# A change to a kernel

A Trainium2 kernel in raw Bass. Each change is traced through the code before it is run; then its result is given, and at the end why.

## The inputs

From the reference program:

~~~python
D_MODEL = 2048
BATCH = 1
SEQ = 256
DEPTH = 1
D_MIX = D_MODEL
D_RWKV = D_MIX // 2
RWKV_HEAD = 64
RWKV_HEADS = D_RWKV // RWKV_HEAD
D_POOL = D_MIX - D_RWKV
POOL_WINDOWS = (2, 4, 8, 16)
N_POOL_GROUPS = len(POOL_WINDOWS)
POOL_GROUP = D_POOL // N_POOL_GROUPS
DECAY_LORA = max(32, int(round(1.8 * D_RWKV ** 0.5 / 32)) * 32)
AAA_LORA = max(32, int(round(1.8 * D_RWKV ** 0.5 / 32)) * 32)
GATE_LORA = max(32, int(round(0.6 * D_RWKV ** 0.8 / 32)) * 32)
RWKV_SPLITS = (D_RWKV, 2 * D_RWKV, 3 * D_RWKV, 3 * D_RWKV + DECAY_LORA, 3 * D_RWKV + DECAY_LORA + AAA_LORA)
N_RWKV_COLS = 3 * D_RWKV + DECAY_LORA + AAA_LORA + GATE_LORA
D_IN = N_RWKV_COLS + D_POOL
D_FF = ((8 * D_MODEL // 3 + 255) // 256) * 256
CONV_WIDTH = 3
N_MOD = 6
RMS_EPS = 1e-6
GN_EPS = 64e-5
L2_EPS = 1e-12
ROPE_THETA = 500000.0
NORM_EPS = 1e-6
BLOCK = 128
MAX_POS_OFFSET = 1024
MLA_HEADS = D_MODEL // 128
MLA_NOPE = 128
MLA_ROPE = 64
MLA_V = 128
MLA_QK = MLA_NOPE + MLA_ROPE
def setup_inputs(seed=0):
    out = dict(first_inputs(seed))
    for name, value in second_inputs(seed + 1).items():
        if name != "x":
            out[name + "_2"] = value
    return out
def setup_inputs(seed=0):
    import zlib
    import numpy as np
    out = dict(_drawn_inputs(seed))
    spreads = {}
    factors = {'b_ada': 3.097,
     'w2': 2.704,
     'a0': 4.572,
     'ln_x_w': 4.393,
     'ln_x_b': 8.0,
     'pool_b': 8.0,
     'conv_b': 8.0,
     'g_pre_2': 4.044,
     'g_post_2': 5.399,
     'g_kv_2': 8.0}
    for name, (base, spread) in spreads.items():
        noise = np.random.default_rng([zlib.crc32(name.encode()), seed]).standard_normal(out[name].shape)
        drawn = base * np.exp(spread * noise) if base else spread * noise
        out[name] = jnp.asarray(drawn.astype(out[name].dtype))
    for name, factor in factors.items():
        out[name] = (out[name] * factor).astype(out[name].dtype)
    return out
~~~

## The kernel

This version passes the check below. Parts that the changes do not touch are left out, as marked.

~~~python
from contextlib import ExitStack
import concourse.bass as bass
from concourse import mybir
F32 = mybir.dt.float32
F32R = mybir.dt.float32r
I32 = mybir.dt.int32
ACT = mybir.ActivationFunctionType
ALU = mybir.AluOpType
AX = mybir.AxisListType
P = 128
T = 256
D = 2048
# ... lines 13 to 33 left out
    def up(self, name, k=1):
        self.n[name] = self.n.get(name, 0) + k
        return self.n[name]
    def at(self, name):
        return self.n.get(name, 0)
SLOTS = 4
UNIT, SLOT_OF, SLOT_BEFORE, WIDE, LANDED = {}, [], [], [], []
def lay_units():
    keys = [("in", q, c) for q in range(4) for c in range(3)] + [("rkv", k) for k in range(24)]
    first = len(keys)
    keys += [("w_out", k) for k in range(16)]
    for i in range(12):
        up = [("up", i, k) for k in range(8)] if i < 11 else []
        down = [("down", i - 1, s) for s in range(4)] if i else []
        keys += up + down
    keys += [("kv", k) for k in range(5)]
    keys += ATTENTION + [("gl", k) for k in range(1, 16)]
    keys += DILATED + [("w_o", k) for k in range(16)]
    last, landed = {}, [0] * (SLOTS + 2)
    for n, key in enumerate(keys):
        if n < 12:
            slot = (0, 1, 4, 5)[n % 4]
        else:
            slot = (n - 9 if n < first else n - first) % SLOTS
        UNIT[key] = n
        SLOT_OF.append(slot)
        SLOT_BEFORE.append(last.get(slot))
        WIDE.append(4 * (416, 512, 384)[key[2]] if key[0] == "in" else {("kv", 4): 1024}.get(key, 2048))
        landed[slot] += 32 if key[-1] == "qr" else 16
        LANDED.append(landed[slot])
        last[slot] = n
    return first, len(keys)
def dilated_units():
    keys = []
    for i in range(8):
        if i % 4 == 0:
            keys += [("dv", i // 4, g, q) for g in range(3) for q in range(4)]
        keys += [("dil", i, n) for n in range(7)]
    keys += [("glz", k) for k in range(4)]
    for k in range(8):
        keys += [("dproj", k)] + [("glz", 2 * k + 4 + m) for m in range(2) if k < 6]
    return keys
DILATED = dilated_units()
DIL_AT = {key: p for p, key in enumerate(DILATED)}
SCORES_AT = {DIL_AT["dil", i, 6]: i for i in range(8)}
TURNED_AT = {p + 2: i for p, i in SCORES_AT.items()}
MIXED_AT = {p + 3: i for p, i in SCORES_AT.items()}
def attention_units():
    keys = []
    for half in range(2):
        for i in range(4):
            keys += [("mla", half, i, w) for w in ("qr", "q0", "q1", "kvb", "z0", "z1")]
        keys += [("proj", half, k) for k in range(8)]
    keys.remove(("mla", 1, 0, "qr"))
    keys.insert(keys.index(("proj", 0, 0)), ("mla", 1, 0, "qr"))
# ... lines 89 to 94 stand in the diff
    ctx = ExitStack()
    with ctx:
        ctx.enter_context(nc.sbuf_tensor("arena", [P, (229344 - 16512) // 4 - 8], F32))
        def at(name, kb, shape, dt=F32):
            return nc.alloc_sbuf_tensor_at(name, shape, dt, offset=BASE + int(kb * KB))
        def sem(name):
            return ctx.enter_context(nc.semaphore(name))
        def sems(name, n):
            return [sem(f"{name}{k}") for k in range(n)]
        W0 = 96
        xT = at("xT", 0, [P, DT, T])
        PLACE = (48, 64, 16, 32, W0 + 56, W0 + 32)
        ring = [at(f"ring{s}", PLACE[s], [P, 2048]) for s in range(SLOTS + 2)]
        WL = [at(f"w_low{s}", PLACE[s], [P, 2048], F32R) for s in range(SLOTS + 2)]
        WH = [at(f"w_high{s}", PLACE[s] + 8, [P, 2048], F32R) for s in range(SLOTS + 2)]
        AD = [at(f"ada{k}", 16 + 8 * k, [P, 2048]) for k in range(4)]
        AF = [at(f"adf{k}", W0 + 72 + 8 * k, [P, 2048]) for k in range(2)]
        con = at("con", 80, [P, C_WKV])
        par = at("par", 89, [P, N_PAR])
        mod = at("mod", 92.5, [P, 9 * DT])
        cact = at("cact", 93.25, [P, 32])
        small = at("small", 93.5, [P, 64])
        eps = at("eps", 93.75, [P, 4])
        pc = at("pc", 94, [P, RT, 4])
        gs = at("gs", 94.25, [P, DT])
        post = at("post", 94.75, [P, T], I32)
        ACTS = at("acts", W0, [P, DT, 2, T], F32R)
        AH, AL = ACTS[:, :, 0, :], ACTS[:, :, 1, :]
        rkv = at("rkv", W0 + 32, [P, 24, T])
        aa = at("aa", W0 + 56, [P, RT, T])
        gg = at("gg", W0 + 64, [P, RT, T])
        sg = at("sg", W0 + 72, [P, RT, T])
        yp = at("yp", W0 + 88, [P, RT, T])
        zp = at("zp", W0 + 88, [P, RT, T])
        w2a2 = at("w2a2", W0 + 96, [P, 1024])
        g2a = at("g2a", W0 + 100, [P, 1024])
        g2b = at("g2b", W0 + 104, [P, 1024])
        pwt = at("pwt", W0 + 48, [P, 4, 2, T])
        tw = at("tw", W0 + 80, [P, T])
        ta = at("ta", W0 + 81, [P, T])
        tg = at("tg", W0 + 82, [P, T])
        tg2 = at("tg2", W0 + 83, [P, T])
        raws = at("raws", 0, [P, 11, 288])
        raw = [at(f"raw{b}", W0 + 108 + 1.125 * b, [P, 272]) for b in range(2)]
        dsh = at("dsh", W0 + 110.25, [P, T])
        pa = [at(f"pa{b}", 12.375 + 1.0625 * b, [P, 272]) for b in range(2)]
        ztmp = at("ztmp", 14.5, [P, T])
# ... lines 142 to 165 left out
        S = [at(f"S{g}", W0 + 12 + 2 * g, [P, RT, CH]) for g in range(2)]
# ... lines 167 to 183 left out
        cva = [at(f"cva{b}", W0 + 61 + b, [P, T]) for b in range(4)]
        sil = at("sil", W0 + 66, [P, T])
        hfu = at("hfu", W0 + 67, [P, T])
# ... lines 187 to 231 left out
        bank = [ctx.enter_context(nc.psum_tensor(f"bank{b}", [P, 512], F32)) for b in range(8)]
# ... lines 233 to 255 left out
        x_free = {b: sem(f"x_free{b}") for b in (4, 5, 7)}
# ... lines 257 to 264 left out
        raw_free = sem("raw_free")
# ... lines 266 to 268 left out
        dve_seq = sem("dve_seq")
        act_to_dve = sem("act_to_dve")
        dve_to_act = sem("dve_to_act")
# ... lines 272 to 293 left out
        XB = (4, 5, 7)
# ... lines 295 to 302 left out
        freed = {}
# ... lines 304 to 346 left out
        def _(sp):
# ... lines 348 to 410 left out
            for k in range(2, 24):
# ... lines 412 to 416 left out
                elif k in (8, 9, 11, 12, 14, 15, 17, 18, 20, 21, 23):
# ... lines 418 to 440 left out
            def downs(i, ss):
                for s in ss:
                    load(("down", i, s), w_down[i * 512:i * 512 + 512, 512 * s:512 * s + 512], kt=4, cols=512)
# ... lines 444 to 477 left out
            for key in ATTENTION + [("gl", k) for k in range(1, 16)]:
# ... lines 479 to 491 left out
                elif w == "qr":
# ... lines 493 to 500 left out
                elif w[0] == "q":
# ... lines 502 to 506 left out
            for key in DILATED:
# ... lines 508 to 511 left out
                elif key[0] == "dil":
# ... lines 513 to 515 left out
                elif key[0] == "glz":
# ... lines 517 to 529 left out
        def _(pool):
# ... lines 531 to 533 left out
            def after(ins):
                ins.then_inc(pool_seq, 1)
                pool.wait_ge(pool_seq, B.up("pool_seq"))
            def summed(o, src, n, first=0):
                for j in range(n):
# ... lines 539 to 541 left out
                    elif j:
# ... lines 543 to 561 left out
            for t, (block, _) in enumerate(FIRST_TURNS):
                for eighth in range(8):
                    pool.wait_ge(f_landed[k % 2], 16 * (k // 2 + 1))
                    for j in range(2):
                        w = AE[k % 2][:, 512 * j:512 * j + 512]
                        col = cact[:, DT * block + 2 * eighth + j:DT * block + 2 * eighth + j + 1]
                        if eighth == j == 0:
                            ins = pool.tensor_scalar(acc_e[t][:, :], w, col, None, ALU.mult)
                        else:
                            after(pool.tensor_scalar(prod_e[:, :], w, col, None, ALU.mult))
                            ins = pool.tensor_tensor(acc_e[t][:, :], prod_e[:, :], acc_e[t][:, :], ALU.add)
                        if j == 0:
                            after(ins)
                    k += 1
                    ins.then_inc(f_free, 1)
# ... lines 577 to 627 left out
        def _(pe):
            B = Book()
            def x_bank(b):
                pe.wait_ge(x_free[b], B.up(f"x_free{b}"))
                return bank[b]
# ... lines 633 to 659 left out
            def begin(n, b):
                pe.wait_ge(low_done, n + 1)
                pe.wait_ge(bank_free[b], B.up(f"bank_free{b}"))
                freed[n] = B.at(f"bank_free{b}") + 1
# ... lines 664 to 669 left out
            def std(key, b, cols=P):
# ... lines 671 to 673 left out
                freed[n] = B.at(f"bank_free{b}") + 1
# ... lines 675 to 683 left out
            def paired(key, b, cols=P):
# ... lines 685 to 687 left out
                freed[n] = B.at(f"bank_free{b}") + 1
# ... lines 689 to 740 left out
            def rms_sum(src, n, from_bank=None):
                o = x_bank(4)
# ... lines 743 to 750 left out
            def in_units(q, c):
# ... lines 752 to 754 left out
                if q == 0:
                    for b in ((0, 1), (2, 3), (5, 7))[c]:
                        if b < 4:
                            pe.wait_ge(bank_free[b], B.up(f"bank_free{b}"))
                        else:
                            x_bank(b)
# ... lines 761 to 785 left out
            def second_stage():
# ... lines 787 to 789 left out
                for j in range(RT):
                    o = x_bank(XB[n % 3])
# ... lines 792 to 795 left out
                for j in range(0, RT, 2):
                    o = x_bank(XB[n % 3])
# ... lines 798 to 803 left out
            def pooled(groups):
                for g in groups:
                    o = x_bank(XB[g % 3])
# ... lines 807 to 826 left out
            for k in range(24):
                if k == 1:
                    second_stage()
                elif k == 8:
# ... lines 831 to 833 left out
                elif k == 10:
                    pe.wait_ge(zp_ready, 8)
                    pooled((3,))
                elif k == 18:
                    o = x_bank(5)
                    pe.wait_ge(act_to_pe, B.up("act_to_pe"))
                    x_done(token_sums(o, kksq))
                elif k == 20:
                    pe.wait_ge(norms_ready, B.up("norms_ready"))
                    for g in range(3):
                        x_done(spread(x_bank(XB[g]), g))
# ... lines 845 to 848 left out
            for b in XB:
# ... lines 850 to 987 left out
                                 False, True))
                    mod_piece()
                    if n == 0:
                        ada(*acc_e)
            for k in ("S", "Y"):
                in_sbuf(1, k, 1)
            pe.wait_ge(dve_to_pe, B.up("dve_to_pe", 4))
            block_sums("mean", lambda k: rkv[:, 16 + 2 * k:18 + 2 * k, :])
            for p in range(2):
                mod_piece()
            o = k_bank("var")
            for k in range(4):
                pe.wait_ge(act_to_pe, B.up("act_to_pe"))
                mm = token_sums(o, tmp1, (2 * k, 2 * k + 1))
            k_done(mm)
            mod_piece()
            pe.wait_ge(norms_ready, B.up("norms_ready"))
            for k in range(4):
                k_done(spread(k_bank("varb", k), k))
            for p in range(5):
                mod_piece()
            pe.wait_ge(high_done, UNIT["w_out", 0] + 1)
            pe.wait_ge(bank_free[0], B.up("bank_free0"))
            freed[UNIT["w_out", 0]] = B.at("bank_free0") + 1
            wh, wl = w_parts(UNIT["w_out", 0], 16, P)
            for n, j in enumerate((8, 9, 10, 11, 12, 13, 14, 15, 0, 1, 2, 3, 4, 5, 6, 7)):
                if n == 0:
                    pe.wait_ge(y_ready, 1)
                elif n >= 8 and j % 2 == 0:
                    pe.wait_ge(y_ready, 2 + j // 2)
                both = ACTS[:, j, :, :].rearrange("p a b -> p (a b)")
                pe.matmul(bank[0][:, :], wh[:, j], both, start=n == 0, stop=False, skip_group_check=True)
            pe.wait_ge(low_done, UNIT["w_out", 0] + 1)
            for j in range(16):
                mm = pe.matmul(bank[0][:, 0:T], wl[:, j], AH[:, j, :], start=False, stop=j == 15, skip_group_check=True)
            mm.then_inc(unit_done, 1)
            for k in range(1, 16):
                paired(("w_out", k), k % 4)
            def tile_sums(o, total, squares, n, first, start=True):
                pe.matmul(o, cc(C_ONES), total[:, :], start=start, stop=False, skip_group_check=True)
                for j in range(n):
                    if first is not None:
                        pe.wait_ge(sq_done, first + j + 1)
                    mm = pe.matmul(o, cc(C_ONES), squares[:, j, :], start=False, stop=j == n - 1, skip_group_check=True)
                return mm
            o = x_bank(4)
            pe.wait_ge(sums_ready, 1)
            x_done(tile_sums(o[:, 0:T], ssum, sq[:, 14:16, :], 2, 14))
# ... lines 1036 to 1043 stand in the diff
                for m in range(4):
                    o, ms = bank[s] if m < 2 else o2, slice(m * P, m * P + P)
                    for j in range(4):
                        mm = three(o[:, m % 2 * T:m % 2 * T + T], wh[:, j, ms], wl[:, j, ms],
                                   HH[i % 2][:, j, :], HL[i % 2][:, j, :], j == 0 and m % 2 == 0, j == 3)
                mm.then_inc(unit_done, 1)
            for i in range(12):
                if i == 0:
                    tiled([("up", 0, k) for k in range(3)], 0)
                    std(("up", 0, 3), 3)
                elif i < 11:
                    for k in range(4):
                        paired(("up", i, k), k)
                if i < 11:
                    for k in range(4, 8):
                        paired(("up", i, k), k % 4)
                if i:
                    for s in range(4):
                        down(i - 1, s)
                    ada(acc2[(i - 1) % 2])
            o = x_bank(4)
            for j in range(4):
                pe.wait_ge(sq_done, 24 + j + 1)
                pe.matmul(o[:, 0:T], cc(C_ONES), sqy[0][:, j, :], start=j == 0, stop=False, skip_group_check=True)
            ox = x_bank(7)
            for j in range(4):
                pe.matmul(ox[:, 0:T], cc(C_ONES), sqx[0][:, j, :], start=j == 0, stop=False, skip_group_check=True)
            pe.wait_ge(sums_ready, 3)
            x_done(tile_sums(o[:, 0:T], sumy, sqy[1], 4, 28, False))
            pe.wait_ge(act_to_pe, B.up("act_to_pe"))
            x_done(tile_sums(ox[:, 0:T], sumx, sqx[1], 4, None, False))
            tiled([("kv", k) for k in range(3)], DT)
            std(("kv", 3), 3)
            begin(UNIT["kv", 4], 0)
            wh, wl = w_parts(UNIT["kv", 4], 16, 64)
            for j in range(16):
                mm = three(bank[0][0:64, 0:T], wh[:, j], wl[:, j], AH[:, j, :], AL[:, j, :], j == 0, j == 15)
            mm.then_inc(unit_done, 1)
            rms_sum(cksq, 4, 3)
            def turn(o, p):
                for n in range(3):
                    to = (n + 1) % 3 * P
                    mm = pe.transpose(o[:, to:to + P], p[:, n * P:n * P + P], cc(C_ID))
                return mm
            def turned():
                for h in range(2):
                    pe.wait_ge(dve_to_pe, B.up("dve_to_pe"))
                    x_done(turn(x_bank(4 + h), Pr[:, h, :]))
            def mixed():
                o = x_bank(7)
# ... lines 1094 to 1100 left out
            for half in range(2):
                for i in range(4):
# ... lines 1103 to 1116 left out
                    o2 = x_bank(7)
# ... lines 1118 to 1124 left out
                    for tt in range(2):
                        ts = slice(tt * P, tt * P + P)
                        o = o2[:, tt * T:tt * T + T].rearrange("p (h n) -> p h n", h=2)
# ... lines 1128 to 1135 left out
                    score = [x_bank(4 + h) for h in range(2)]
# ... lines 1137 to 1162 left out
            for p, key in enumerate(DILATED):
                if key[0] == "dv":
                    values(key, 2 * (key[2] % 2))
                elif key[0] == "dil":
                    paired(key, key[2] % 4)
                elif key[0] == "glz":
# ... lines 1169 to 1173 left out
                if p in SCORES_AT:
                    pe.wait_ge(dve_to_pe, B.up("dve_to_pe"))
                    for g in range(3):
                        o = x_bank(XB[g])
                        pe.matmul(o[:, 0:T], qd[:, g, P:T], kd[:, g, :], start=True, stop=True)
                        x_done(pe.matmul(o[:, T:T + P], qd[:, g, 0:P], kd[:, g, 0:P], start=True, stop=True))
                if p in TURNED_AT:
                    pe.wait_ge(dve_to_pe, B.up("dve_to_pe"))
                    for g in range(3):
                        x_done(turn(x_bank(XB[g]), Pr[:, g, :]))
                if p in MIXED_AT:
                    for b in XB:
                        pe.wait_ge(x_free[b], B.at(f"x_free{b}") + 1)
                    o = x_bank(4)
# ... lines 1188 to 1205 left out
            o = x_bank(4)
# ... lines 1207 to 1209 left out
        def _(act):
# ... lines 1211 to 1225 left out
            def from_dve():
                act.wait_ge(dve_to_act, B.up("dve_to_act"))
            def mod_piece(k=1):
                for _ in range(k):
# ... lines 1230 to 1233 left out
                    elif q == 4:
# ... lines 1235 to 1248 left out
            def h_high(shift, hf):
                for j in range(DT):
                    from_dve()
# ... lines 1252 to 1257 left out
            from_dve()
            rms(xT[:, :, :], 1.0 / D, sq[:, :, :])
            for p in range(4):
# ... lines 1261 to 1264 left out
                for j in range(4 * p, 4 * p + 4):
                    from_dve()
                    act.activation(AH[:, j, :], hf[:, j, :], ACT.Copy).then_inc(act_to_dve, 1)
            def copy_raw(b, rb, rows=P):
                act.wait_ge(raw_free, B.up("raw_free"))
# ... lines 1270 to 1283 left out
            from_dve()
# ... lines 1285 to 1291 left out
            def second_stage():
                n = 0
                for j in range(RT):
                    xw()
                    b = XB[n % 3]
# ... lines 1297 to 1299 left out
                for j in range(0, RT, 2):
                    xw()
                    b = XB[n % 3]
# ... lines 1303 to 1305 left out
            for k in range(24):
# ... lines 1307 to 1314 left out
                elif k == 18:
                    xw()
                    act.activation(hn[:, :, :], bank[5][:, 0:2 * DT], ACT.Sqrt).then_inc(x_free[5], 1)
                elif k == 21:
# ... lines 1319 to 1338 left out
                    mod_piece()
                for hb in range(2):
                    o, f = k_get(tt, "ZV", hb)
                    act.activation(Z[:, hb, :, :], o[:, :], ACT.Copy).then_inc(f, 1)
                mod_piece()
                for c in range(2):
                    n = 2 * tt + c
                    rows = slice(CH * c, CH * c + CH)
                    if n == 0:
                        for k in range(4):
                            u = use_of["bonus", k]
                            act.wait_ge(k_free[u % NK], u // NK + 1)
                    o, f = k_get(tt, "YS", c)
                    act.activation(rkv[:, 16:24, CH * n:CH * n + CH], o[:, :].rearrange("p (a b) -> p a b", a=RT),
                                   ACT.Copy).then_inc(f, 1)
                    mod_piece(2)
                    for hb in range(2):
                        o, f = k_get(tt, "U", c, hb)
                        act.activation(U[rows, hb, :, :], o[rows, :], ACT.Copy).then_inc(f, 1)
                    mod_piece(2)
            act.activation(AH[:, 8:16, :], yp[:, :, :], ACT.Copy).then_inc(act_to_dve, 1)
            for k in range(4):
                u = use_of["mean", k]
                act.wait_ge(k_free[u % NK], u // NK + 1)
                js = slice(2 * k, 2 * k + 2)
                act.activation(tmp1[:, js, :], kkn[:, js, :], ACT.Square).then_inc(act_to_pe, 1)
            sqrt_table()
            mod_piece(2)
            ahead(UNIT["w_out", 0])
            o, f = k_get("var")
            act.activation(hn[:, :, :], o[:, 0:2 * DT], ACT.Sqrt, bias=eps[:, 1:2], scale=1.0 / 64).then_inc(f, 1)
            mod_piece()
            for k in range(4):
                from_dve()
                js = slice(2 * k, 2 * k + 2)
                act.activation(AH[:, js, :], yo[:, js, :], ACT.Copy).then_inc(act_to_dve, 1)
                if k == 1:
                    ahead(UNIT["w_out", 1])
                elif k == 2:
                    mod_piece(4)
            mod_piece()
            ahead(UNIT["w_out", 2])
            for k in range(16):
                act.wait_ge(bank_free[k % 4], freed[UNIT["w_out", k]])
                act.activation(sq[:, k, :], xT[:, k, :], ACT.Square).then_inc(sq_done, 1)
                ahead(min(UNIT["w_out", k] + 3, UNIT["up", 0, 1]))
            root(4, rstd, 1.0 / D)
# ... lines 1386 to 1393 stand in the diff
                act.activation(HH[i % 2][:, k, :], hfu[:, :], ACT.Copy).then_inc(act_to_dve, 1)
            for i in range(12):
                for k in range(8):
                    if i < 11:
                        ahead(UNIT["up", i, k] + 2)
                    if k % 2 == 1 and (k > 1 or i):
                        high(i - (k == 1), (k // 2 - 1) % 4)
                    if i < 11:
                        unit("up", i, k)
                        act.wait_ge(raw_free, B.up("raw_free"))
# ... lines 1404 to 1410 stand in the diff
                    if k == 1 and i == 11:
                        break
            for s in range(4):
                ahead(UNIT["down", 9, s] + 2)
            act.activation(gain[:, :], pr("norm_f", 0, DT), ACT.Square).then_inc(act_seq, 1)
            act.wait_ge(act_seq, B.up("act_seq"))
            act.activation(gain[:, :], gain[:, :], ACT.Sqrt, bias=eps[:, 0:1]).then_inc(act_seq, 1)
            act.wait_ge(act_seq, B.up("act_seq"))
            ahead(UNIT["down", 10, 3])
            for s in range(4):
                if s == 1:
                    act.wait_ge(f_free, 8 * N_FIRST + 4 * N_FFN)
                    from_dve()
                    act.activation(sinM[:, :], ang[:, 0, :], ACT.Sin)
                    act.activation(sinD[:, :], ang[:, 1, :], ACT.Sin)
                    act.activation(cosM[:, :], tang[:, 0, :], ACT.Sin)
                    act.activation(cosD[:, :], tang[:, 1, :], ACT.Sin).then_inc(act_to_dve, 1)
                    sqrt_table()
                if s > 1:
                    ahead(UNIT["kv", s - 2])
                    act.wait_ge(sums_ready, s)
                x, y = sqx[s % 2], sqy[s % 2]
                for m in range(2):
# ... lines 1434 to 1440 stand in the diff
                        act.activation(y[:, j, :], xT[:, 4 * s + j, :], ACT.Square, scale=gain[:, 4 * s + j:4 * s + j + 1])\
                            .then_inc(sq_done, 1)
            act.activation(sqx[1][:, :, :], xT[:, 12:16, :], ACT.Square).then_inc(act_to_pe, 1)
            root(4, rsty, 1.0 / D, 2)
            ahead(UNIT["kv", 2])
            h_high(6 * DT, hf)
            ahead(UNIT["kv", 3])
            root(7, rstx, 1.0 / D)
            for k in range(4):
                unit("kv", k)
                act.activation(ckv[:, k, :], bank[k][:, 0:T], ACT.Copy)
                act.activation(cksq[:, k, :], bank[k][:, 0:T], ACT.Square).then_inc(bank_free[k], 1)
            unit("kv", 4)
            for h in range(2):
                act.activation(kpe[64 * h:64 * h + 64, :], bank[0][0:64, 0:T], ACT.Copy)
                act.activation(rsw[64 * h:64 * h + 32, :], bank[0][32:64, 0:T], ACT.Copy)
                ins = act.activation(rsw[64 * h + 32:64 * h + 64, :], bank[0][0:32, 0:T], ACT.Copy)
            ins.then_inc(bank_free[0], 1)
            xw()
            act.activation(rtm[:, :], bank[4][:, 0:T], ACT.Sqrt, bias=eps[:, 0:1], scale=1.0 / 512)\
                .then_inc(x_free[4], 1)
            from_dve()
            act.activation(CKH[:, :, :], ckv[:, :, :], ACT.Copy).then_inc(act_to_dve, 1)
            def taken_qr(half, i):
                unit("mla", half, i, "qr")
                act.activation(qr[:, :], bank[1][:, 0:T], ACT.Copy)
                for r in range(0, P, 64):
                    act.activation(rsw[r:r + 32, :], bank[1][r + 32:r + 64, 0:T], ACT.Copy)
                    ins = act.activation(rsw[r + 32:r + 64, :], bank[1][r:r + 32, 0:T], ACT.Copy)
                ins.then_inc(bank_free[1], 1)
            def turned():
                for h in range(2):
                    xw()
                    act.activation(PT[:, h, :], bank[4 + h][:, 0:384], ACT.Copy).then_inc(x_free[4 + h], 1)
            def mixed(i):
                B.up("x_full")
                from_dve()
                act.activation(flat(BH)[:, bass.ds(i * 512, 512)], flat(af), ACT.Copy).then_inc(act_to_dve, 1)
            def half_of(o, b):
                act.activation(o, bank[b][:, 0:T], ACT.Copy).then_inc(half_taken, 1)
            def summed(b, *key):
                act.wait_ge(bank_free[b], freed[UNIT[key]])
            def gate(k):
                unit("gl", k)
                if k >= 6:
                    act.wait_ge(sgl_free, k - 5)
                half_of(sgl[k // 2 % 3][:, k % 2, :], k % 4)
# ... lines 1488 to 1495 left out
            for half in range(2):
                for i in range(4):
# ... lines 1498 to 1512 left out
                    for h in range(2):
                        B.up("x_full")
                        from_dve()
# ... lines 1516 to 1545 left out
            for p, key in enumerate(DILATED):
                ahead(UNIT[key] + 2)
                if p - 1 in SCORES_AT:
                    B.up("x_full", 3)
                    from_dve()
# ... lines 1551 to 1553 left out
                if p - 1 in TURNED_AT:
                    for g in range(3):
                        xw()
                        act.activation(PT[:, g, :], bank[XB[g]][:, 0:384], ACT.Copy).then_inc(x_free[XB[g]], 1)
                if p - 1 in MIXED_AT:
                    i = MIXED_AT[p - 1]
                    B.up("x_full")
                    from_dve()
# ... lines 1562 to 1569 left out
                elif key[0] == "dil":
# ... lines 1571 to 1579 left out
                elif key[0] == "glz":
# ... lines 1581 to 1587 left out
                elif key[1] >= 6:
# ... lines 1589 to 1592 left out
            from_dve()
            sqrt_table()
            for k in range(16):
                unit("w_o", k)
                act.activation(oo[:, k, :], bank[k % 4][:, 0:T], ACT.Copy).then_inc(half_taken, 1)
                act.wait_ge(bank_free[k % 4], freed[UNIT["w_o", k]])
# ... lines 1599 to 1602 left out
        def _(v):
            B = Book()
            f32 = lambda t: t.bitcast(F32)
            def seq(ins):
                ins.then_inc(dve_seq, 1)
                v.wait_ge(dve_seq, B.up("dve_seq"))
# ... lines 1609 to 1646 left out
            def modulated(p):
# ... lines 1648 to 1652 left out
                for j in js:
                    v.tensor_scalar(hf[:, j, :], hf[:, j, :], gs[:, j:j + 1], mod[:, j:j + 1], ALU.mult, ALU.add)\
                        .then_inc(dve_to_act, 1)
                for j in js:
                    from_act()
                    ins = v.tensor_tensor(AL[:, j, :], hf[:, j, :], f32(AH[:, j, :]), ALU.subtract)
                return ins
            def h_tiles(shift, hf, third, rstd=rstd):
                for j in range(DT + 2):
                    if j < DT:
                        v.scalar_tensor_tensor(hf[:, j, :], xT[:, j, :], gs[:, j:j + 1], rstd[:, :], ALU.mult, ALU.mult)\
                            .then_inc(dve_to_act, 1)
# ... lines 1665 to 1673 left out
            v.memset(eps[:, 0:1], 1e-6).then_inc(dve_to_act, 1)
# ... lines 1675 to 1689 left out
            for b in range(2):
                v.memset(raw[b][:, 0:16], 0.0).then_inc(raw_free, 1)
# ... lines 1692 to 1715 left out
            v.memset(small[:, 62:63], 0.0).then_inc(dve_to_act, 1)
            v.memset(small[:, 61:62], 0.0).then_inc(gate_pe, 1)
            B.n["raw_free"] = 2
            def second_stage_over():
                v.wait_ge(x_full, B.up("x_full", 12))
                for n in range(12):
                    B.up(f"x_free{XB[n % 3]}")
# ... lines 1723 to 1727 left out
            def pooled(groups):
                for g in groups:
                    xw()
                    b = XB[g % 3]
                    for m in range(2):
                        k = 2 * g + m
                        ins = v.tensor_scalar(yp[:, k, :], bank[b][:, m * T:m * T + T], pr("pool_b", k), pr("pool_s", k),
                                              ALU.add, ALU.mult)
                    ins.then_inc(x_free[b], 1)
                    B.up(f"x_free{b}")
            def scaled(k, b):
                xw()
                ins = v.tensor_tensor(kk[:, 2 * k:2 * k + 2, :], kk[:, 2 * k:2 * k + 2, :],
                                      bank[b][:, :].rearrange("p (a b) -> p a b", a=2), ALU.mult)
                if b == 6:
                    seq(ins)
                else:
                    ins.then_inc(x_free[b], 1)
# ... lines 1746 to 1763 left out
            for k in range(24):
# ... lines 1765 to 1768 left out
                v.scalar_tensor_tensor(rkv[:, k, :], dsh[:, :], pr("mu", k), cur, ALU.mult, ALU.add)\
                    .then_inc(raw_free, 1)
                v.wait_ge(raw_free, B.up("raw_free"))
                if k == 2:
                    second_stage_over()
                elif k == 4:
                    chunk_sums(0, 4)
                elif k == 6:
                    chunk_sums(4, 4)
                elif k == 8:
                    pooled((0, 1, 2))
                elif k == 10:
# ... lines 1781 to 1788 left out
                elif k == 16:
# ... lines 1790 to 1793 left out
                elif k == 18:
# ... lines 1795 to 1799 left out
                elif k == 20:
                    for g in range(4):
                        scaled(g, (XB + (6,))[g])
                    seq(v.tensor_tensor(aa[:, :, :], kk[:, :, :], aa[:, :, :], ALU.mult))
                elif k == 21:
                    a_and_b()
                elif k == 23:
# ... lines 1807 to 1900 left out
            for k in range(4):
# ... lines 1902 to 1907 left out
                v.tensor_tensor(yo[:, js, :], yo[:, js, :], bon[:, js, :], ALU.add).then_inc(dve_to_act, 1)
# ... lines 1909 to 1920 left out
            C1, C2, C3 = 6.28125, 0.0019350051879882812, 3.019916e-07
            MAGIC = 12582912.0
            def angle(k, o, quarter, add):
                a, tr = ang[:, k, :], tred[:, k, :]
                seq(v.tensor_scalar(tr, a, INV, quarter, ALU.mult, ALU.add))
                seq(v.tensor_scalar(tr, tr, MAGIC, MAGIC, ALU.add, ALU.subtract))
                seq(v.scalar_tensor_tensor(o, tr, -C1, a, ALU.mult, ALU.add))
                seq(v.scalar_tensor_tensor(o, tr, -C2, o, ALU.mult, ALU.add))
                seq(v.scalar_tensor_tensor(o, tr, -C3, o, ALU.mult, ALU.add))
                seq(v.tensor_scalar(o, o, add, PI, ALU.add, ALU.min))
                seq(v.tensor_scalar(o, o, -PI, None, ALU.max))
            seq(v.tensor_copy(posf[:, :], post[:, :]))
            ahead("w_out", 0, to=1)
            for k in range(16):
                if k in (2, 8):
                    seq(v.tensor_scalar(ang[:, k // 8, :], posf[:, :], pr("freq", k // 8 * 2), None, ALU.mult))
                    angle(k // 8, tang[:, k // 8, :], 0.25, 1.5707964)
                elif k in (5, 11):
                    angle(k // 8, ang[:, k // 8, :], 0.0, 0.0)
                unit("w_out", k)
                seq(v.scalar_tensor_tensor(xT[:, k, :], bank[k % 4][:, 0:T], mod[:, 2 * DT + k:2 * DT + k + 1],
                                           xT[:, k, :], ALU.mult, ALU.add))
                v.scalar_tensor_tensor(xT[:, k, :], bank[k % 4][:, T:2 * T], mod[:, 2 * DT + k:2 * DT + k + 1],
                                       xT[:, k, :], ALU.mult, ALU.add).then_inc(bank_free[k % 4], 1)
                B.up(f"bank_free{k % 4}")
                ahead("w_out", k)
            def taken(b):
                v.wait_ge(bank_free[b], B.at(f"bank_free{b}") + 1)
            for s in range(4):
                taken(s)
            moved(4)
            seq(v.reciprocal(rstd[:, :], rstd[:, :]))
            v.memset(small[:, 62:63], 0.0).then_inc(gate_sp, 1)
            h_tiles(3 * DT, hf2, ("up", 0, 2))
            ahead("up", 0, 3, to=0)
            def conv(i, n):
                u = rawu[n % 2]
                if i == 0 and n < 4:
                    raw_tile(n % 4)
                else:
                    added(u[:, 2:T + 2], n % 4)
                gate = n % 2
                o = sil[:, :] if gate else cva[n // 2 % 2][:, :]
                k = 4 * i + n // 2 + 44 * gate
                seq(v.tensor_scalar(o, u[:, 2:T + 2], pr("conv", 3 * k + 2), pr("conv_b", k), ALU.mult, ALU.add))
                seq(v.scalar_tensor_tensor(o, u[:, 1:T + 1], pr("conv", 3 * k + 1), o, ALU.mult, ALU.add))
                v.scalar_tensor_tensor(o, u[:, 0:T], pr("conv", 3 * k), o, ALU.mult, ALU.add).then_inc(raw_free, 1)
# ... lines 1968 to 1975 stand in the diff
                if k < 3:
                    seq(ins)
# ... lines 1978 to 1990 stand in the diff
                    return
                turn, (q, m) = h // 8, divmod(h % 8, 2)
                k = 8 * N_FIRST + h // 2
                if m == 0:
                    v.wait_ge(f_landed[k % 2], 16 * (k // 2 + 1))
                acc = acc2[turn % 2][:, :]
                for j in (2 * m, 2 * m + 1):
                    col = cact[:, (0 if turn < 4 else DT) + 4 * q + j:(0 if turn < 4 else DT) + 4 * q + j + 1]
                    w = AF[k % 2][:, 512 * j:512 * j + 512]
                    if q == j == 0:
                        seq(v.tensor_scalar(acc, w, col, None, ALU.mult))
                    elif j < 3:
                        seq(v.scalar_tensor_tensor(acc, w, col, acc, ALU.mult, ALU.add))
                    else:
                        v.scalar_tensor_tensor(acc, w, col, acc, ALU.mult, ALU.add).then_inc(f_free, 1)
                        v.wait_ge(f_free, k + 1)
                if h % 8 == 7:
                    v.memset(small[:, 56:57], 0.0).then_inc(ada_sums, 1)
            B.n["turn_half"] = -2
            def down_sums(r):
# ... lines 2011 to 2023 stand in the diff
                    if i < 11:
                        ahead("up", i, n)
                    if n % 2 and (n > 1 or i):
# ... lines 2027 to 2035 stand in the diff
                    turn_half()
                    if n == 7 and 0 < i < 10:
                        down_sums(i - 1)
                    if n == 1 and i == 11:
                        break
# ... lines 2041 to 2047 stand in the diff
                if s < 2:
                    ahead("down", 10, 2 + s, to=0)
                elif s == 3:
                    ahead("kv", 0, to=0)
                tiles = range(4 * s, 4 * s + 4)
                for k in tiles:
                    seq(v.scalar_tensor_tensor(xT[:, k, :], dacc[:, k, :], mod[:, 5 * DT + k:5 * DT + k + 1], xT[:, k, :],
# ... lines 2055 to 2070 stand in the diff
            seq(v.tensor_tensor(gs[:, :], gs[:, :], pr("norm_f", 0, DT), ALU.mult))
            moved(4)
            seq(v.reciprocal(rsty[:, :], rsty[:, :]))
            from_act()
            h_tiles(6 * DT, hf, ("kv", 2), rsty)
            ahead("kv", 3, to=0)
            moved(7)
            seq(v.reciprocal(rstx[:, :], rstx[:, :]))
            for k in range(4):
                ahead("kv", k)
                raw_tile(k)
            ahead("kv", 4)
            raw_tile(0)
            def rotate(o, cos, sin, pair):
                seq(v.tensor_tensor(o, o, cos, ALU.mult))
                seq(v.tensor_tensor(pair, pair, sin, ALU.mult))
                return v.tensor_tensor(o, o, pair, ALU.add)
            seq(v.tensor_scalar(sinM[:, :], sinM[:, :], pr("freq", 1), None, ALU.mult))
            seq(v.tensor_scalar(sinD[:, :], sinD[:, :], pr("freq", 3), None, ALU.mult))
            seq(rotate(kpe[:, :], cosM[:, :], sinM[:, :], rsw[:, :]))
            moved(4)
            normed(ckv[:, :, :], ckv[:, :, :], rtm, 4)
            seq(v.tensor_tensor(ckv[:, :, :], ckv[:, :, :], wide("g_kv", 4), ALU.mult))
            v.memset(small[:, 61:62], 0.0).then_inc(dve_to_act, 1)
            from_act()
            v.tensor_tensor(CKL[:, :, :], ckv[:, :, :], f32(CKH[:, :, :]), ALU.subtract).then_inc(dve_to_pe, 1)
            v.wait_ge(extra_landed, 80)
            def scored(b, p, scale, m):
                seq(v.scalar_tensor_tensor(p, bank[b][:, 0:384], scale, con[:, C_BLK + 384 * m:C_BLK + 384 * m + 384],
                                           ALU.mult, ALU.add))
            def opened(k):
                seq(v.tensor_scalar(k, k, 1.0, None, ALU.add))
                v.memset(small[:, 63:64], 0.0)
                seq(v.reciprocal(k, k))
            def turned_qr(half, i):
                ahead("mla", half, i, "qr")
                raw_tile(1)
                seq(rotate(qr[:, :], cosM[:, :], sinM[:, :], rsw[:, :]))
            def mixed(i):
                xw()
                v.tensor_tensor(flat(af), bank[7][:, :], flat(zs), ALU.mult).then_inc(x_free[7], 1)
                B.up("x_free7")
                v.wait_ge(x_free[7], B.at("x_free7") + 1)
                v.memset(small[:, 61:62], 0.0).then_inc(dve_to_act, 1)
                from_act()
                o = bass.ds(i * 512, 512)
                v.tensor_tensor(flat(BL)[:, o], flat(af), f32(flat(BH)[:, o]), ALU.subtract).then_inc(mix_ready, 1)
            for half in range(2):
                for i in range(4):
# ... lines 2120 to 2137 left out
                    for h in range(2):
# ... lines 2139 to 2145 left out
                        v.tensor_reduce(small[:, 4 * h + 1:4 * h + 2], p[:, T:384], AX.X, ALU.max, negate=True)\
                            .then_inc(dve_to_act, 1)
# ... lines 2148 to 2173 left out
                for k in range(8):
# ... lines 2175 to 2177 left out
                    if half == 0:
                        ins = v.tensor_copy(o, bank[k % 4][:, :])
                    else:
                        ins = v.tensor_tensor(o, bank[k % 4][:, :], o, ALU.add)
                    ins.then_inc(bank_free[k % 4], 1)
# ... lines 2183 to 2200 left out
            for p, key in enumerate(DILATED):
                ahead(*key)
                if p - 1 in SCORES_AT:
                    for g in range(3):
                        xw()
                        b = XB[g]
# ... lines 2207 to 2212 left out
                    v.tensor_reduce(small[:, 1:2], Pr[:, :, T:384], AX.XY, ALU.max, negate=True)\
                        .then_inc(dve_to_act, 1)
# ... lines 2215 to 2219 left out
                if p - 1 in MIXED_AT:
                    i = MIXED_AT[p - 1]
                    for b in XB:
# ... lines 2223 to 2228 left out
                    v.memset(small[:, 61:62], 0.0).then_inc(dve_to_act, 1)
# ... lines 2230 to 2234 left out
                elif key[0] == "dil":
                    n = key[2]
                    if n < 6:
# ... lines 2238 to 2241 left out
                        ins = rotate(dst[0:32, n // 2, :], cosD[0:32, :], sinD[0:32, :], rsw[0:32, :])
                        if n == 5:
                            ins.then_inc(dve_to_pe, 1)
                        else:
                            seq(ins)
# ... lines 2247 to 2251 left out
                elif key[0] == "glz":
                    added(sgz[key[1] // 2 % 3][:, key[1] % 2, :], key[1] % 2)
                elif key[0] == "dproj":
# ... lines 2255 to 2268 left out
            v.tensor_tensor(gs[:, :], mod[:, 8 * DT:9 * DT], pr("g_post", 0, DT), ALU.mult).then_inc(dve_to_act, 1)
# ... lines 2270 to 2301 left out
        before = near & ((col >= row) if m == 1 else True)
# ... lines 2303 to 2352 left out
~~~

## The check

Each version is built for the chip and then run in the instruction-level simulator with its race detector on. The run must end, and the outputs must be finite and agree with the reference within bounds. A version can fail by a data race, a semaphore race, a deadlock, NaN or inf, wrong values, a read of memory that it has not written, or a refusal by the build. The simulator fills memory that was never written with NaN and refuses most reads of bytes that still belong to an earlier tile.

## Change 1, to the kernel above

~~~diff
--- before.py
+++ after.py
@@ -89,6 +89,8 @@
     keys.insert(keys.index(("proj", 1, 0)), ("gl", 0))
     return keys
 ATTENTION = attention_units()
+def down_bank(i, s):
+    return (4, 5, 7)[(4 * i + s) % 3]
 FIRST_PART, N_UNITS = lay_units()
 def program(nc, xT_in, consts, att_consts, params, pos, w_ada, w_in, w2, a2, g2, pool_w, w_out, w_up, w_down,
             w_ada2, w_in2, w_kvb, w_mla, w_dil, w_o, out):
@@ -1036,8 +1038,9 @@
             def down(i, s):
                 n = UNIT["down", i, s]
                 begin(n, s)
-                o2 = x_bank(4 + s % 2)
-                freed["down", s] = B.at(f"x_free{4 + s % 2}") + 1
+                b = down_bank(i, s)
+                o2 = x_bank(b)
+                freed["down", s] = B.at(f"x_free{b}") + 1
                 wh, wl = w_parts(n, 4, 512)
                 if s == 0:
                     pe.wait_ge(dve_to_pe, B.up("dve_to_pe"))
@@ -1386,8 +1389,8 @@
             ahead(UNIT["up", 0, 2])
             h_high(3 * DT, hf2)
             ahead(UNIT["up", 0, 3])
-            def finish():
-                from_dve()
+            def finish(i):
+                act.wait_ge(raw_free, B.at("raw_free") + (1 if i < 11 else 2))
                 act.activation(sil[:, :], sil[:, :], ACT.Silu).then_inc(act_to_dve, 1)
             def high(i, k):
                 from_dve()
@@ -1404,7 +1407,7 @@
                         act.activation(rawu[k % 2][:, 2:T + 2], bank[k % 4][:, 0:T], ACT.Copy)\
                             .then_inc(bank_free[k % 4] if i == 0 and k < 4 else half_taken, 1)
                     if k % 2 == 0 and (k or i):
-                        finish()
+                        finish(i)
                     if k == 7 and 0 < i < 10:
                         for s in range(4):
                             ahead(UNIT["down", i - 1, s] + 2)
@@ -1434,7 +1437,7 @@
                     if m == 0:
                         act.wait_ge(bank_free[s], freed[UNIT["down", 10, s]])
                     else:
-                        act.wait_ge(x_free[4 + s % 2], freed["down", s])
+                        act.wait_ge(x_free[down_bank(10, s)], freed["down", s])
                     for j in (2 * m, 2 * m + 1):
                         if s < 3:
                             act.activation(x[:, j, :], xT[:, 4 * s + j, :], ACT.Square)
@@ -1968,8 +1971,7 @@
                 v.wait_ge(raw_free, B.up("raw_free"))
             def gated(k):
                 from_act()
-                seq(v.tensor_tensor(hfu[:, :], sil[:, :], cva[k % 2][:, :], ALU.mult))
-                v.memset(small[:, 61:62], 0.0).then_inc(dve_to_act, 1)
+                v.tensor_tensor(hfu[:, :], sil[:, :], cva[k % 2][:, :], ALU.mult).then_inc(dve_to_act, 1)
             def low_hidden(i, k):
                 from_act()
                 ins = v.tensor_tensor(HL[i % 2][:, k, :], hfu[:, :], f32(HH[i % 2][:, k, :]), ALU.subtract)
@@ -1978,13 +1980,13 @@
                 else:
                     ins.then_inc(dve_to_pe, 1)
                     v.wait_ge(dve_to_pe, B.up("dve_to_pe"))
-            def evicted(s, m, ins):
+            def evicted(r, s, m, ins):
                 if m == 0:
                     ins.then_inc(bank_free[s], 1)
                     B.up(f"bank_free{s}")
                 else:
-                    ins.then_inc(x_free[4 + s % 2], 1)
-                    B.up(f"x_free{4 + s % 2}")
+                    ins.then_inc(x_free[down_bank(r, s)], 1)
+                    B.up(f"x_free{down_bank(r, s)}")
             def turn_half():
                 h = B.up("turn_half") - 1
                 if h < 0 or h >= 8 * N_FFN:
@@ -2011,13 +2013,13 @@
                 for s in range(4):
                     ahead("down", r, s)
                     unit("down", r, s)
-                    for m, o in ((0, bank[s]), (1, bank[4 + s % 2])):
+                    for m, o in ((0, bank[s]), (1, bank[down_bank(r, s)])):
                         d = dacc[:, 4 * s + 2 * m:4 * s + 2 * m + 2, :]
                         u = o[:, :].rearrange("p (a b) -> p a b", a=2)
                         if r:
-                            evicted(s, m, v.tensor_tensor(d, u, d, ALU.add))
+                            evicted(r, s, m, v.tensor_tensor(d, u, d, ALU.add))
                         else:
-                            evicted(s, m, v.tensor_copy(d, u))
+                            evicted(r, s, m, v.tensor_copy(d, u))
                 ada_take(5 * DT + 4 * r)
             for i in range(12):
                 for n in range(8):
@@ -2027,9 +2029,7 @@
                         low_hidden(i - (n == 1), (n // 2 - 1) % 4)
                     if i < 11:
                         conv(i, n)
-                    if n % 2 and i < 11:
-                        v.memset(small[:, 61:62], 0.0).then_inc(dve_to_act, 1)
-                    elif n % 2 == 0 and (n or i):
+                    if n % 2 == 0 and (n or i):
                         gated((n // 2 - 1) % 4)
                     if n == 1 and i == 11:
                         v.memset(small[:, 61:62], 0.0).then_inc(dve_to_act, 1)
@@ -2041,7 +2041,7 @@
             down_sums(9)
             for s in range(4):
                 taken(s)
-            for b in (4, 5):
+            for b in XB:
                 v.wait_ge(x_free[b], B.at(f"x_free{b}") + 1)
             v.wait_ge(ada_free, N_EARLY + 1 + 10 + 1)
             for s in range(4):
@@ -2055,16 +2055,16 @@
                                                ALU.mult, ALU.add))
                 unit("down", 10, s)
                 for k in tiles:
-                    o = bank[s] if k % 4 < 2 else bank[4 + s % 2]
+                    o = bank[s] if k % 4 < 2 else bank[down_bank(10, s)]
                     ins = v.scalar_tensor_tensor(xT[:, k, :], o[:, k % 2 * T:k % 2 * T + T], mod[:, 5 * DT + k:5 * DT + k + 1],
                                                  xT[:, k, :], ALU.mult, ALU.add)
                     if k % 2:
-                        evicted(s, k % 4 // 2, ins)
+                        evicted(10, s, k % 4 // 2, ins)
             ada_take(5 * DT + 40)
             ahead("kv", 1, to=0)
             for s in range(4):
                 taken(s)
-            for b in (4, 5):
+            for b in XB:
                 v.wait_ge(x_free[b], B.at(f"x_free{b}") + 1)
             v.wait_ge(ada_free, N_EARLY + 1 + N_FFN + 1)
             seq(v.scalar_tensor_tensor(gs[:, :], mod[:, 7 * DT:8 * DT], 1.0, pr("g_pre", 0, DT), ALU.add, ALU.mult))
~~~

### Trace

1. Hunks in order.
 - `down_bank(i, s)` is a new module function giving `(4, 5, 7)[(4 * i + s) % 3]`.
 - PE `down`: the second output bank moves from `4 + s % 2` to `down_bank(i, s)`. This touches `x_free` and `freed["down", s]`.
 - ACT `finish(i)`: `from_dve()` becomes a wait on `raw_free` at `B.at + 1`, or `+ 2` for i = 11.
 - The caller becomes `finish(i)`.
 - ACT tail: the square of m = 1 waits on `x_free[down_bank(10, s)]`.
 - DVE `gated`: `seq` and the memset go, and `dve_to_act` rides on the multiply into `hfu`.
 - `evicted` gains `r`; `down_sums` reads the new bank.
 - The memset after each odd conv, which incremented `dve_to_act`, is removed.
 - The two closing waits over (4, 5) now run over `XB`; the tail reads the new bank.

2. Does the `raw_free` threshold name the right conv? DVE sets `B.n["raw_free"] = 2` after two memset increments, and each conv adds one. ACT's book counts copies: `act.wait_ge(raw_free, B.up("raw_free"))`. If a copy is ACT's c-th, it needs raw_free >= c, so conv c-2 is done, which fits two `rawu` buffers. Conv c leaves raw_free at c+2.
 - First trip, i = 0, k = 2: the copy is c, the pair to finish ends at conv k = 1, which is c-1 and leaves c+1. The wait is c+1.
 - Middle, i = 5, k = 0: conv (4,7) is c-1, and the wait is again c+1.
 - Last, i = 11, k = 0: no copy is made, c still names (10,7), and its conv leaves c+2. The wait is c+2.

 All three name the gate conv exactly. The increment sits on the third instruction writing `sil`, and the two before it are `seq`-ed, so completion covers the whole of `sil`.

3. Can another increment meet that wait? Each conv ends in `v.wait_ge(raw_free, B.up("raw_free"))`, so the convs increment one after another. The only visible writers of `raw_free` in this phase are convs. A cycle? Conv k-1 needs copy k-1 and, through `low_hidden`, `high` of trip k-1. ACT issues both before `finish` at k. The old memset followed the same conv, so the release point has not moved later.

4. `dve_to_act` balance. Removed increments: odd n with i < 11, 11 × 4 = 44. Removed waits: `finish` runs 3 times for i = 0, 4 × 10 for i = 1..10 and once for i = 11, which is 44. Remaining: 44 `gated` increments against `high` at 3 + 40 + 1 = 44. The memset at n = 1, i = 11 still feeds the `from_dve()` at s = 1. The books agree.

5. With `seq` gone from `gated`, is any DVE access left bare? The Trainium skill's VectorE page warns that program order does not make a same-engine read after write safe, so a semaphore path or an explicit drain is required.
 - `hfu`: `low_hidden` reads it at the next odd n. It first does `from_act()`, met by `high`, whose activation followed `from_dve()` on the multiply's completion. The path is gated → `dve_to_act` → high → `act_to_dve` → low_hidden.
 - `sil`: the next writer is conv at odd n, and the loop calls `low_hidden` before `conv(i, n)`, so the same path covers it.
 - `cva[k % 2]`: at n = 4, `gated(1)` reads cva[1], while conv n = 4 wrote cva[0]. The next writer of cva[1] is conv n = 6, after low_hidden at n = 5.
 - Next write of `hfu`: at n+2, after `low_hidden`, which ends in `seq(ins)` for k < 3 or a wait on `dve_to_pe`.
 - At i = 11: n = 0 does `gated(3)`, n = 1 does `low_hidden(10, 3)`, then the loop breaks. Nothing is left open.

6. `act_to_dve` is shared by `finish` and `high`. Could `finish` increment before DVE took `high`'s? `finish` at k waits for conv k-1, which DVE issues after `low_hidden` of trip k-1, and that one waited for `high`. Finish and high therefore alternate strictly, in DVE's order: gated at 2, low at 3, gated at 4.

7. Banks by hand, g = 4i + s. For i = 0: 4, 5, 7, 4. For i = 1: 5, 7, 4, 5. For i = 9 (g 36..39): 4, 5, 7, 4. For i = 10 (g 40..43): 5, 7, 4, 5. Over 44 units banks 4 and 5 have 15 uses each and bank 7 has 14. PE calls `x_bank(b)` once per use and `evicted` increments and books the same name once, so counts advance together. Every shown call of `evicted` passes `r` or 10.

8. Is bank 7 free at its first use, down(0, 2)? The former next user was `ox = x_bank(7)`, with no shown increment of `x_free[7]` between `w_out` and it, so that wait was already satisfiable before the FFN. The WKV phase's readers are finished earlier: `w_out` waits for `y_ready` of the normalised tiles, which need the "var" and "varb" sums. Up units use banks 0 to 3. The bank used by `ada` is in left-out lines; bank 6 is the one PSUM bank outside 0..3 and `XB`, but this is not printed. That stays a residual risk.

9. Does `dacc` stay ordered? Eviction of g adds onto what g-4 wrote. PE's down g-1 waited for the eviction of g-4, and DVE takes g after `unit("down", r, s)`, which comes after it in PE order. For g = 4: down(0,3) on bank 4 waited for the eviction of g = 0. The m = 0 half has `begin(n, s)` waiting on `bank_free[s]`. Before the tail, DVE waits on all of `XB` at `B.at + 1`, covering g = 37, 38 and 39.

10. Is DVE's own count of x_free7 trustworthy? Part of its bookkeeping is left out. Later `mixed` uses `B.up("x_free7")` then waits at `B.at("x_free7") + 1`, so the book is meant to hold every increment, and `evicted` keeps it so. An ACT increment from `root(7)` cannot precede the final XB wait: it follows `h_high`, which needs DVE's later `h_tiles`.

11. ACT tail: `freed["down", s]` is overwritten each i and holds i = 10 when ACT's code is laid. For s = 0 and s = 3, both on bank 5, thresholds v and v+1 differ. PE's s = 3 waited for v, so the increments are ordered. For s = 1 both sides name bank 7, and for s = 2 bank 4. Then `x_bank(4)` waits for g = 42 and `x_bank(7)` for g = 41; DVE evicts both without needing those sums.

12. Operand legality: DVE reads one PSUM tensor per instruction, as before, and PE writes a single 2 KiB bank with `start` only at m even and j = 0. The PSUM page says such a first matmul clears the bits of the whole bank, so the second half, at m odd, overwrites; bank 7 behaves the same way.

13. Weighing: no fault follows from the printed lines. The riskiest new access is ACT's `Silu` on `sil` without the old handshake, closed by conv's `.then_inc(raw_free, 1)` at exactly c+1 or c+2. The next is bank 7's first use, closed by `w_out`'s wait for `y_ready` as in step 8, apart from the unseen `ada` bank. The forecast is a pass.

Verdict before the run: it passes the check (chance of passing: 86 in 100).

### Result

The version passed the check. It also gave the right result on a Trainium2 chip.

## Why change 1 passed

A near version failed with a data race:

~~~text
RaceCondition: Single-core race (core 0)
WRITE(sil_162) without proper synchronization with prior op WRITE(sil_162) which is Activation instruction #565, but this WRITE is only synchronized with Activation instructions through #564.
Prior Instruction I-21635 : ACT Activation wait:S[raw_free]>=113 out=[dt.float32@sil_162_set:[[256, 128], [1, 256]]] in=[dt.float32@sil_162_set:[[256, 128], [1, 256]], 0, 1, 0] func=ActivationFunctionType.Silu  update:S[act_to_dve]++1
[cut]
~~~

From that version to this one:

~~~diff
--- before.py
+++ after.py
@@ -1390,6 +1390,6 @@
             h_high(3 * DT, hf2)
             ahead(UNIT["up", 0, 3])
-            def finish():
-                act.wait_ge(raw_free, B.at("raw_free") + 1)
+            def finish(i):
+                act.wait_ge(raw_free, B.at("raw_free") + (1 if i < 11 else 2))
                 act.activation(sil[:, :], sil[:, :], ACT.Silu).then_inc(act_to_dve, 1)
             def high(i, k):
@@ -1408,5 +1408,5 @@
                             .then_inc(bank_free[k % 4] if i == 0 and k < 4 else half_taken, 1)
                     if k % 2 == 0 and (k or i):
-                        finish()
+                        finish(i)
                     if k == 7 and 0 < i < 10:
                         for s in range(4):
~~~

The riskiest place is ACT's `Silu` on `sil`. The old `from_dve()` handshake is gone, so its only order against the conv that fills `sil` is a count on `raw_free`.

DVE sets `B.n["raw_free"] = 2` and each conv adds one, so the c-th conv leaves c+2. ACT's book holds c after the c-th copy. For i < 11, `finish` follows the next tile's copy c, the gate conv is c-1, and c+1 is exact.

At i = 11, k = 0 there is no copy, so the book still names tile (10, 7). Its conv leaves c+2, and `(1 if i < 11 else 2)` supplies that.

The near version used `+ 1` everywhere. Its message prints `wait:S[raw_free]>=113`; with 24 + 88 = 112 copies booked, 113 is already reached by conv (10, 6). That `Silu`, Activation #565, could therefore run before conv (10, 7) had written `sil`. The later WRITE is synchronized only through #564; it is likely that conv, since the message is cut. With `+ 2` the wait is 114, which only conv (10, 7) completes.

The rule comes from the message: two writes to `sil` need a synchronization path. The counts come from the code. The near version on a chip: not run.

The trace in hindsight. The forecast was right. Step 2 decided it: it ran the first, middle and last trips and found that at i = 11 the book "still names (10,7)" and the wait must be c+2, which is the line separating this version from the racing one. Step 4's 44 against 44, step 7's 15, 15 and 14 bank uses, and steps 9 and 11 recount correctly. 

Step 8 rested on left-out lines for the bank of `ada`, and step 10 partly on left-out bookkeeping of `x_free7`. The pass shows no conflict on bank 7 and no fault in those counts in the simulator; the separate chip run gave the right result.

To carry over. When a handshake is replaced by a threshold taken from a running count of another instruction, recompute the threshold on the trip where that instruction is not issued, here the `finish` at i = 11 with no copy before it.
